# A change to a kernel

A Trainium2 kernel in Tile. Each change is traced through the code before it is run; then its result is given, and at the end why.

## The inputs

From the reference program:

~~~python
D_MODEL = 1024
BATCH = 1
SEQ = 1024
DEPTH = 1
DEC_BATCH = 8
DEC_SEQ = 4
PAST_LEN = 8192
PAGE_SIZE = 128
H_A = 4
DK_A = 128
DV_A = 128
QK_A = H_A * DK_A
VW_A = H_A * DV_A
QKV_W = 2 * QK_A + VW_A
CONV_A = 4
CHUNK_A = 64
H_B = 4
E_B = 128
DV_B = 128
HE_B = H_B * E_B
VW_B = H_B * DV_B
CHUNK_B = 32
D_FF = 2816
CONV_F = 3
EPS = 1e-6
IN_SPLITS = (QK_A, QK_A, VW_A, H_A, H_A, VW_A, HE_B, HE_B, VW_B, VW_B, D_MODEL, D_MODEL)
N_IN = sum(IN_SPLITS)
kernel_name = "gdn_hgrn2_convffn_hybrid_step"
_drawn_inputs = setup_inputs
def setup_inputs(seed: int = 0) -> dict:
    key = jax.random.key(seed)
    ks = jax.random.split(key, 24)
    f32 = jnp.float32
    def nrm(k, shape, scale):
        return jax.random.normal(k, shape, f32) * scale
    dt_init = jnp.exp(jax.random.uniform(ks[10], (DEPTH, H_A), f32, math.log(1e-3), math.log(1e-1)))
    return {
        "x_prompt": nrm(ks[0], (BATCH, SEQ, D_MODEL), 1.0),
        "x_sample": nrm(ks[1], (DEC_BATCH, DEC_SEQ, D_MODEL), 1.0),
        "cache_conv_qkv": nrm(ks[2], (DEPTH, DEC_BATCH, CONV_A - 1, QKV_W), 1.0),
        "state_delta": nrm(ks[3], (DEPTH, DEC_BATCH, H_A, DK_A, DV_A), 0.05),
        "state_hgrn": nrm(ks[4], (DEPTH, DEC_BATCH, H_B, E_B, DV_B), 0.1),
        "cache_ffn_conv": nrm(ks[5], (DEPTH, DEC_BATCH, CONV_F - 1, D_FF), 1.0),
        "g_attn": 1.0 + nrm(ks[6], (DEPTH, D_MODEL), 0.02),
        "w_in": nrm(ks[7], (DEPTH, D_MODEL, N_IN), D_MODEL ** -0.5),
        "w_conv_a": nrm(ks[8], (DEPTH, CONV_A, QKV_W), CONV_A ** -0.5),
        "a_log": jnp.log(jax.random.uniform(ks[9], (DEPTH, H_A), f32, 1.0, 16.0)),
        "dt_bias": dt_init + jnp.log(-jnp.expm1(-dt_init)),
        "g_out_a": 1.0 + nrm(ks[11], (DEPTH, DV_A), 0.02),
        "w_branch_a": nrm(ks[12], (DEPTH, VW_A, D_MODEL), VW_A ** -0.5),
        "lb_logits": nrm(ks[13], (DEPTH + 1, HE_B), 0.5),
        "g_out_b": 1.0 + nrm(ks[14], (DEPTH, DV_B), 0.02),
        "w_branch_b": nrm(ks[15], (DEPTH, VW_B, D_MODEL), VW_B ** -0.5),
        "w_out": nrm(ks[16], (DEPTH, D_MODEL, D_MODEL), D_MODEL ** -0.5),
        "g_ffn": 1.0 + nrm(ks[17], (DEPTH, D_MODEL), 0.02),
        "w_ffn_gate": nrm(ks[18], (DEPTH, D_MODEL, D_FF), D_MODEL ** -0.5),
        "w_ffn_up": nrm(ks[19], (DEPTH, D_MODEL, D_FF), D_MODEL ** -0.5),
        "w_ffn_conv": nrm(ks[20], (DEPTH, CONV_F, D_FF), CONV_F ** -0.5),
        "w_ffn_down": nrm(ks[21], (DEPTH, D_FF, D_MODEL), D_FF ** -0.5),
        "g_final": 1.0 + nrm(ks[22], (D_MODEL,), 0.02),
    }
def setup_inputs(seed=0):
    import zlib
    import numpy as np
    out = dict(_drawn_inputs(seed))
    spreads = {}
    factors = {'g_out_a': 7.301, 'g_out_b': 8.0, 'g_ffn': 2.76, 'g_final': 2.816}
    for name, (base, spread) in spreads.items():
        noise = np.random.default_rng([zlib.crc32(name.encode()), seed]).standard_normal(out[name].shape)
        drawn = base * np.exp(spread * noise) if base else spread * noise
        out[name] = __import__('jax').numpy.asarray(drawn.astype(out[name].dtype))
    for name, factor in factors.items():
        out[name] = (out[name] * factor).astype(out[name].dtype)
    return out
~~~

## The kernel

This version passes the check below. Parts that the changes do not touch are left out, as marked.

~~~python
from contextlib import ExitStack
import concourse.bass as bass
import concourse.tile as tile
from concourse import mybir
from concourse.masks import make_identity
from concourse._compat import with_exitstack
F32 = mybir.dt.float32
F32R = mybir.dt.float32r
BF16 = mybir.dt.bfloat16
U32 = mybir.dt.uint32
U8 = mybir.dt.uint8
AF = mybir.ActivationFunctionType
ALU = mybir.AluOpType
P = 128
D = 1024
KD = D // P
SEQ = 1024
NBAT = 8
STEP = 4
T = SEQ + NBAT * STEP
NT = 9
NC = 8
BW = 352
NB = 3
NG = 4
GW = 256
H = 4
FF = 2816
# ... lines 29 to 34 stand in the diff
@with_exitstack
def hybrid_step(ctx: ExitStack, tc: tile.TileContext, ins, outs):
    nc = tc.nc
    I = ins
    y_p, y_s, cq_p, dl_p, hg_p, fc_p, cq_s, dl_s, hg_s, fc_s = outs
    PSUM = bass.MemoryType.PSUM
    DRAM = bass.MemoryType.DRAM
    const = ctx.enter_context(tc.tile_pool(name="const", bufs=1))
    hbuf = ctx.enter_context(tc.tile_pool(name="hbuf", bufs=1))
    wpool = ctx.enter_context(tc.tile_pool(name="wpool", bufs=2))
    gp = ctx.enter_context(tc.tile_pool(name="gp", bufs=2))
    psd = ctx.enter_context(tc.tile_pool(name="psd", bufs=4, space=PSUM))
    psm = ctx.enter_context(tc.tile_pool(name="psm", bufs=4, space=PSUM))
    dram = ctx.enter_context(tc.tile_pool(name="dram", bufs=1, space=DRAM))
    def PSD(name="pd"):
        return psd.tile([P, 512], F32, name=name, tag="pd")
    def PSM(name="pm"):
        return psm.tile([P, 512], F32, name=name, tag="pm")
    def hslot(i, shape, dt, name):
        return hbuf.tile(shape, dt, name=name, tag=f"h{i}")
    ident = const.tile([P, P], F32, name="ident")
    make_identity(nc, ident)
    pexp = const.tile([P, 2, 9], F32, name="pexp")
    nc.gpsimd.memset(pexp[:, 0, :], -0.5)
    nc.gpsimd.memset(pexp[:, 1, :], 0.5)
    def power(out, in_, which):
        n, w = in_.shape
        nc.gpsimd.tensor_tensor(out, in_, pexp[:n, which, :w], ALU.pow)
    hhi = hslot(0, [P, KD, T], F32R, "hhi")
    hlo = hslot(1, [P, KD, T], F32R, "hlo")
# ... lines 65 to 75 stand in the diff
                w = ap.shape[-1]
                nc.sync.dma_start(out=raw[:, k0:k0 + nk, :w], in_=ap.rearrange("(k p) n -> p k n", p=P))
                k0 += nk
            split(hi[:, :k0, j * P:j * P + w], lo[:, :k0, j * P:j * P + w], raw[:, :k0, :w], eng)
        return hi, lo
    w_in = I["w_in"].rearrange("l k n -> (l k) n")
    def w_in_pair(c0, c1):
        return load_w([[(KD, w_in[:, c:c + P])] for c in (c0, c1) if c is not None])
    def mm3(ps, whi, wlo, xhi, xlo, ks):
        n = len(ks)
        for q, (kw, kx) in enumerate(ks):
            nc.tensor.matmul(ps, whi[:, kw], xhi[:, kx], start=q == 0, stop=False)
            nc.tensor.matmul(ps, whi[:, kw], xlo[:, kx], start=False, stop=False)
            nc.tensor.matmul(ps, wlo[:, kw], xhi[:, kx], start=False, stop=q == n - 1)
    NS = NBAT * STEP
# ... lines 91 to 98 left out
    def proj_cm(W, j, m, evac, src=None):
        hi, lo = W
        xhi, xlo = src or (hhi, hlo)
        for nb in range(NB):
            ps = PSD()
            bs = slice(nb * BW, (nb + 1) * BW)
            mm3(ps[:m, :BW], hi[:, :, j * P:j * P + m], lo[:, :, j * P:j * P + m], xhi[:, :, bs], xlo[:, :, bs],
                [(k, k) for k in range(KD)])
            evac(nb, ps[:m, :BW])
            yield
# ... lines 109 to 132 left out
    def norm(t, xt, g_bc, work, xn, sq=None):
        n = rows(t)
        ss = work.tile([P, 1], F32, name="ss", bufs=4)
        rs = work.tile([P, 1], F32, name="rs", bufs=4)
        nc.scalar.activation((xn if sq is None else sq)[:n], xt[:n], AF.Square, accum_out=ss[:n])
        nc.vector.tensor_scalar(ss[:n], ss[:n], 1.0 / D, EPS, op0=ALU.mult, op1=ALU.add)
        power(rs[:n], ss[:n], 0)
        nc.vector.scalar_tensor_tensor(xn[:n], xt[:n], rs[:n], g_bc[:n], ALU.mult, ALU.mult)
    def to_cm(t, xn, dst):
        n = rows(t)
        for g in range(2):
            ps = PSM()
            pv = ps.rearrange("p (k n) -> p k n", k=4)
            for k in range(4):
                nc.tensor.transpose(out=pv[:, k, :n], in_=xn[:n, (4 * g + k) * P:(4 * g + k + 1) * P],
                                    identity=ident[:n, :n])
            cs = slice(t * P, t * P + n)
            split(dst[0][:, 4 * g:4 * g + 4, cs], dst[1][:, 4 * g:4 * g + 4, cs], pv[:, :, :n])
# ... lines 151 to 161 left out
    def conv_proj(W, j, width, wT, cacheT, out_cache, dst, dst_s, zp, src=None):
        pad = width - 1
        per = pad + STEP
        zw = pad + SEQ + NBAT * per
        z = zp.tile([P, zw], F32, name="z", tag="z")
        zs = z[:, pad + SEQ:].rearrange("p (b t) -> p b t", t=per)
        nc.gpsimd.memset(z[:, 0:pad], 0.0)
        nc.gpsimd.tensor_copy(zs[:, :, 0:pad], cacheT.rearrange("p (b t) -> p b t", t=pad))
        def ev(nb, ps):
            a = nb * BW
            e = min(a + BW, SEQ)
            nc.scalar.copy(out=z[:, pad + a:pad + e], in_=ps[:, :e - a])
            if nb == NB - 1:
                nc.scalar.copy(out=zs[:, :, pad:], in_=ps[:, e - a:].rearrange("p (b t) -> p b t", t=STEP))
        for i, _ in enumerate(proj_cm(W, j, P, ev, src)):
            if i < NB - 1:
                yield
        nc.gpsimd.tensor_copy(out_cache[:, 0:pad], z[:, SEQ:SEQ + pad])
        nc.gpsimd.tensor_copy(out_cache[:, pad:].rearrange("p (b t) -> p b t", t=pad), zs[:, :, STEP:])
        cw = zw - pad
        co = zp.tile([P, cw], F32, name="co", tag="z")
        nc.vector.tensor_scalar(co, z[:, 0:cw], wT[:, 0:1], None, op0=ALU.mult)
        for q in range(1, width):
            nc.vector.scalar_tensor_tensor(co, z[:, q:q + cw], wT[:, q:q + 1], co, ALU.mult, ALU.add)
        nc.scalar.activation(dst, co[:, :SEQ], AF.Silu)
        cs = co[:, cw - NBAT * per:].rearrange("p (b t) -> p b t", t=per)[:, :, pad:]
        nc.scalar.activation(dst_s.rearrange("p (b t) -> p b t", t=STEP), cs, AF.Silu)
        yield
    def store_conv_cache(src, ntile, r, dst_p, dst_s, pool, tag):
        npad = dst_p.shape[0]
        for k0 in range(0, ntile, 4):
            k1 = min(ntile, k0 + 4)
            w = (k1 - k0) * P
            ps = PSM()
            for k in range(k0, k1):
                nc.tensor.transpose(out=ps[:r, (k - k0) * P:(k - k0 + 1) * P], in_=src[:, k, :], identity=ident)
            rowt = pool.tile([r, 4 * P], F32, name="rowt", tag=tag)
# ... lines 199 to 209 stand in the diff
        t = gp.tile([P, T], F32, name="sl")
        yield from conv_proj(W, j, 4, cwT[:, ti, 24:28], cwT[:, ti, 0:24], cout[:, ti, :], t[:, :SEQ],
                             qkv_s[:, kind, h, :], zp or mp)
        nc.scalar.dma_start(out=qkv_d[kind, h], in_=t[:, :SEQ])
        done.add(("qkv", kind, h))
    start = ExitStack()
    ini = start.enter_context(tc.tile_pool(name="init", bufs=1))
    n1 = start.enter_context(tc.tile_pool(name="n1", bufs=3))
    g_bc = ini.tile([P, D], F32, name="g_bc")
    wab = ini.tile([P, KD, 16], F32R, name="wab")
    rab = ini.tile([P, KD, 8], F32, name="rab")
    xts = {}
    def load_x(t):
        xts[t] = n1.tile([P, D], F32, name="xt", bufs=6)
# ... lines 224 to 243 left out
    def ab_block(nb):
        ps = PSD()
        bs = slice(nb * BW, (nb + 1) * BW)
# ... lines 247 to 251 left out
        nc.scalar.copy(out=abT[:, bs], in_=ps[:16, :BW])
    def rowsT(dst, src, n, r):
        for k0 in range(0, n, 512 // r):
            k1 = min(n, k0 + 512 // r)
            ps = PSM()
            for k in range(k0, k1):
                nc.tensor.transpose(out=ps[:, (k - k0) * r:(k - k0 + 1) * r], in_=src[:r, k * P:(k + 1) * P],
                                    identity=ident[:r, :r])
            nc.vector.tensor_copy(dst[:, k0:k1, :], ps[:, :(k1 - k0) * r].rearrange("p (k r) -> p k r", r=r))
    cw = ini.tile([28, 1536], F32, name="cw")
# ... lines 262 to 291 left out
    ald = const.tile([P, 2, H], F32, name="ald")
    nc.sync.dma_start(out=ald[:, 0, :], in_=I["a_log"].broadcast_to([P, H]))
    nc.sync.dma_start(out=ald[:, 1, :], in_=I["dt_bias"].broadcast_to([P, H]))
    cm1(6)
    next(first[1])
# ... lines 297 to 299 left out
    cm1(8)
    ab_block(2)
    for gen in first:
        for _ in gen:
# ... lines 304 to 310 stand in the diff
    for t in range(NT):
        n = rows(t)
        nc.tensor.transpose(out=pv[:n, t, :], in_=abT[:, t * P:t * P + n], identity=ident[:16, :16])
    nc.vector.tensor_copy(ab[:, :NC, :], pv[:, :NC, 0:8])
    nc.vector.tensor_copy(ab[:32, NC, :], pv[:32, NC, 0:8])
# ... lines 316 to 350 stand in the diff
            s = 1 << l
            nb = 64 // s
            v = lmask[:, l, :].rearrange("p (n r) -> p n r", r=s)
            nc.gpsimd.affine_select(out=v, in_=ones[:, :64].rearrange("p (n r) -> p n r", r=s),
                                    pattern=[[-2 * s, nb], [0, s]], compare_op=ALU.is_ge, fill=0.0, base=0,
                                    channel_multiplier=1)
            nc.gpsimd.affine_select(out=v, in_=v, pattern=[[2 * s, nb], [0, s]], compare_op=ALU.is_ge, fill=0.0,
# ... lines 358 to 369 stand in the diff
    nc.vector.tensor_tensor(lmx, le[:, :, 0], le[:, :, 1], ALU.add)
# ... lines 371 to 384 stand in the diff
        u, y, w, a = (uy[:, k] for k in range(4))
        nc.vector.tensor_tensor(a, ab[:, :, 0:4],
                                ald[:, 1, :].rearrange("p (o h) -> p o h", o=1).broadcast_to([P, NT, H]), ALU.add)
        nc.vector.tensor_scalar(w, a, -1.0, None, op0=ALU.mult)
# ... lines 389 to 392 left out
        nc.vector.scalar_tensor_tensor(y, u, 1.0, y, ALU.subtract, ALU.subtract)
        nc.vector.reciprocal(u, u)
        nc.vector.tensor_tensor(y, y, u, ALU.mult)
        nc.vector.tensor_tensor(w, w, y, ALU.subtract)
        nc.vector.tensor_scalar(a, a, 0.0, None, op0=ALU.max)
        nc.vector.tensor_tensor(a, a, w, ALU.add)
        nc.vector.tensor_tensor(gcol, a, nea.rearrange("p (o h) -> p o h", o=1).broadcast_to([P, NT, H]), ALU.mult)
        for h in range(H):
            hs = slice(32 * h, 32 * h + 32)
# ... lines 402 to 408 stand in the diff
        nc.tensor.matmul(ps[:, 0:32], tri, g8, start=True, stop=True)
        nc.tensor.matmul(ps[:, 32:64], ones, g8, start=True, stop=True)
        nc.tensor.matmul(ps[:, 64:96], ones, gm, start=True, stop=True)
        nc.tensor.matmul(ps[:, 96:97], eem_s[:, 1, :], gb_s[:, 0:1], start=True, stop=True)
        nc.scalar.activation(eG, ps[:, 0:32].rearrange("p (t h) -> p t h", h=H), AF.Exp)
        nc.scalar.activation(eGl, ps[:, 32:64].rearrange("p (t h) -> p t h", h=H), AF.Exp)
        nc.scalar.activation(eGl_s, ps[:, 64:96].rearrange("p (h b) -> p h b", b=NBAT), AF.Exp)
        nc.scalar.activation(eG_s[:, 0:1], ps[:, 96:97], AF.Exp)
        nc.vector.tensor_scalar(neG, eG, -1.0, None, op0=ALU.mult)
        nc.vector.tensor_scalar(eG_s[:, 1:2], eG_s[:, 0:1], -1.0, None, op0=ALU.mult)
        yield
    mixp = ctx.enter_context(ExitStack())
    mp = mixp.enter_context(tc.tile_pool(name="mix", bufs=2))
# ... lines 422 to 432 left out
    def act_work(W, j, func, dst, dst_s, key, post=None):
        t = gp.tile([P, T], F32, name="sl")
        def ev(nb, ps):
            a = nb * BW
            e = min(a + BW, SEQ)
            nc.scalar.activation(t[:, a:e], ps[:, :e - a], func)
            if nb == NB - 1:
                nc.scalar.activation(dst_s, ps[:, e - a:], func)
# ... lines 441 to 450 left out
    def f_work(W, j, h):
        def post(t):
# ... lines 453 to 458 left out
    def ib_work():
        for q in range(2):
            hi, lo = w_in_pair(OFF_IB + q * 256, OFF_IB + q * 256 + P)
# ... lines 462 to 489 left out
    def pair(c0, c1, f0, f1):
        W = w_in_pair(c0, c1)
# ... lines 492 to 496 left out
    def head_post(x, o_sb, ss, eps_t, og, ps_cols):
# ... lines 498 to 508 left out
        for p0 in range(0, npair, 4):
            p1 = min(p0 + 4, npair)
            ps = PSM()
            pv = ps[:, :(p1 - p0) * n].rearrange("p (k t) -> p k t", t=n)
# ... lines 513 to 522 left out
        ps = PSM()
        pv = ps[:, :nk * P].rearrange("p (a h b t) -> p a h b t", a=nk, h=H, t=STEP)
# ... lines 525 to 533 left out
        ps = PSM()
# ... lines 535 to 538 left out
        ks = mp.tile([P, 2, P], F32R, name="ksp", tag="sT", bufs=1)
        ks = [ks[:, 0, :], ks[:, 1, :]]
# ... lines 541 to 568 left out
        c0 = 2 * g
# ... lines 570 to 623 left out
        X = os_tile([P, 8, 32], "X")
# ... lines 625 to 705 left out
                t1 = mp.tile([P, H, P], F32, name="t1", bufs=1)
# ... lines 707 to 747 left out
        ps = PSM()
# ... lines 749 to 762 left out
        ps = PSM()
# ... lines 764 to 780 left out
        ps = PSM()
# ... lines 782 to 784 left out
        ps = PSM()
# ... lines 786 to 789 left out
        ps = PSM()
# ... lines 791 to 793 left out
        ps = yield from sample_products(I["state_delta"], qkv_s[:, 0:2], 2)
        yield 0.3
        yv, t1, ut = mp.tile([P, P], F32, name="yv_s", tag="U2_s", bufs=1), T1("t1_s"), T1("ut_s")
# ... lines 797 to 816 left out
        nc.scalar.activation(kk, f, AF.Copy, bias=1.0, scale=-1.0)
# ... lines 818 to 876 left out
    def hgrn_group(g, St, attn):
# ... lines 878 to 897 left out
        for cc in range(2):
# ... lines 899 to 901 left out
            for h in range(H):
                hs = slice(h * P, (h + 1) * P)
                ch = 2 * h + cc
# ... lines 905 to 926 left out
    def hgrn_sample():
# ... lines 928 to 937 left out
        ps = PSM()
        nc.tensor.transpose(out=ps[:, 0:P], in_=kk, identity=ident)
        nc.scalar.copy(out=kgt, in_=ps[:, 0:P])
        ps = yield from sample_products(I["state_hgrn"], qf_s[:, 0:1], 1)
        yield 0.3
        t1 = T1("t1h", "t1_s")
        nc.scalar.copy(out=t1, in_=ps[:, 0:P])
# ... lines 945 to 963 left out
    for _ in decay_beta():
        for _ in range(4):
# ... lines 966 to 978 left out
    def drive(gen, rate=1.0, every=2):
        i = 0
        while True:
# ... lines 982 to 986 left out
            if side and i % every == 0:
                if next(side[0], None) is None:
                    side.pop(0)
    St = None
    side.append(gdn_sample())
    for g in range(NG):
        St = drive(gdn_group(g, St))
    store_conv_cache(cout, 12, 27, cq_p[0, 0], cq_s.rearrange("l b t c -> (l b t) c"), mp, "z")
    side.append(hgrn_sample())
    attn = mp.tile([P, 8, P], F32, name="attn", tag="kvt", bufs=1)
    nc.gpsimd.memset(attn, 0.0)
    St = None
    for g in range(NG):
        St = drive(hgrn_group(g, St, attn))
# ... lines 1001 to 1011 stand in the diff
            fill.step()
            fill.step()
        nc.sync.dma_start(out=raw[:, x * H:(x + 1) * H, a:b], in_=oT_d[x][:, :, a:b].rearrange("h p t -> p h t"))
# ... lines 1015 to 1026 stand in the diff
    rp = rpx.enter_context(tc.tile_pool(name="res", bufs=3))
# ... lines 1028 to 1064 stand in the diff
                res = rp.tile([P, 2, 256], F32, name="res")
# ... lines 1066 to 1072 stand in the diff
                mm_s(ps[:, :256], ms, hi, lo, [(k, k) for k in range(KD)])
# ... lines 1074 to 1139 stand in the diff
            for q in range(2):
                qs = slice(q * 512, (q + 1) * 512)
# ... lines 1142 to 1170 stand in the diff
_OUTS = [(1, 1024, 1024), (8, 4, 1024), (1, 1, 3, 1536), (1, 1, 4, 128, 128), (1, 1, 4, 128, 128), (1, 1, 2, 2816),
         (1, 8, 3, 1536), (1, 8, 4, 128, 128), (1, 8, 4, 128, 128), (1, 8, 2, 2816)]
def kernel(**inputs):
    import numpy as np
# ... lines 1175 to 1178 left out
    for name in _INS:
        a = np.ascontiguousarray(inputs[name])
        arrays[f"in_{name}"] = a
        ins[name] = nc.dram_tensor(f"in_{name}", a.shape, mybir.dt.from_np(a.dtype), kind="ExternalInput").ap()
    for i, shape in enumerate(_OUTS):
        outs.append(nc.dram_tensor(f"out_{i}", shape, F32, kind="ExternalOutput").ap())
# ... lines 1185 to 1188 left out
~~~

## The check

Each version is built for the chip and then run in the instruction-level simulator with its race detector on. The run must end, and the outputs must be finite and agree with the reference within bounds. A version can fail by a data race, a semaphore race, a deadlock, NaN or inf, wrong values, a read of memory that it has not written, or a refusal by the build. The simulator fills memory that was never written with NaN and refuses most reads of bytes that still belong to an earlier tile. Tile gives a tile its slot at its first write; tiles of one tag take their slots in the order in which the code first writes them, while other ready work may be reordered; a deadlock over slots is found when the kernel is built. The race detector takes semaphore waits and drains, with what follows from them, as order. Queue order serves between TensorE's matmuls and transposes, except in the row-tile case below; on another engine it does not order a compute instruction's write after an earlier compute instruction's read, whatever the distance. It also counts as data races, when nothing orders them, two engines on one PSUM bank and 32-partition quadrant, reads included; two matmuls from different row tiles of one tiling mode into one bank and quadrant; and two Pool instructions in which different Q7 cores both read or both write the same 16 partitions, the cores being counted from each operand's start partition. A wait on an engine's compute instruction covers its earlier compute instructions. Most reads of SBUF or PSUM bytes last written under another tensor's name are refused, padding included.

## Change 1, to the kernel above

~~~diff
--- before.py
+++ after.py
@@ -29,6 +29,9 @@
 NFF = FF // P
 EPS = 1e-6
 OFF_Q, OFF_K, OFF_V, OFF_AB, OFF_OGA = 0, 512, 1024, 1536, 1544
+QT = [(0, 256), (256, 512), (512, 784), (784, T)]
+MID = 512
+QW = 272
 OFF_QB, OFF_FB, OFF_IB, OFF_OGB, OFF_GA, OFF_GB = 2056, 2568, 3080, 3592, 4104, 5128
 def rows(t):
     return P if t < NC else NBAT * STEP
@@ -65,11 +68,15 @@
     def split(hi, lo, src, eng=None):
         nc.scalar.copy(out=hi, in_=src)
         (eng or nc.vector).tensor_tensor(lo, src, hi.bitcast(F32), ALU.subtract)
+    def w8(name):
+        return wpool.tile([P, KD, 256], F32R, name=name, tag="w8", bufs=5)
+    def wraw():
+        return wpool.tile([P, KD, P], F32, name="wraw", bufs=4)
     def load_w(parts, eng=None):
-        hi = wpool.tile([P, KD, 256], F32R, name="whi")
-        lo = wpool.tile([P, KD, 256], F32R, name="wlo")
+        hi = w8("whi")
+        lo = w8("wlo")
         for j, half in enumerate(parts):
-            raw = wpool.tile([P, KD, P], F32, name="wraw")
+            raw = wraw()
             k0 = 0
             w = 0
             for nk, ap in half:
@@ -199,11 +206,13 @@
             nc.scalar.copy(out=rowt[:, :w], in_=ps[:r, :w])
             nc.scalar.dma_start(out=dst_p[:, k0 * P:k1 * P], in_=rowt[0:npad, :w])
             nc.scalar.dma_start(out=dst_s[:, k0 * P:k1 * P], in_=rowt[npad:, :w])
-    cwT = const.tile([P, 12, 28], F32, name="cwT")
+    mixc_x = ExitStack()
+    mixc = mixc_x.enter_context(tc.tile_pool(name="mixc", bufs=1))
+    cwT = mixc.tile([P, 12, 28], F32, name="cwT")
     fwT = const.tile([P, NFF, 19], F32, name="fwT")
     lbT = const.tile([P, H, 2], F32, name="lbT")
-    cout = const.tile([P, 12, 27], F32, name="cout")
-    qkv_s = const.tile([P, 3, H, 32], F32, name="qkv_s")
+    cout = mixc.tile([P, 12, 27], F32, name="cout")
+    qkv_s = mixc.tile([P, 3, H, 32], F32, name="qkv_s")
     done = set()
     def qkv_work(W, j, kind, h, zp=None):
         ti = (4, 0, 8)[kind] + h
@@ -304,7 +313,7 @@
             pass
     rowsT(fwT, fw, NFF, 19)
     rowsT(lbT, lr, H, 2)
-    ab = const.tile([P, NT, 8], F32, name="ab")
+    ab = mixc.tile([P, NT, 8], F32, name="ab")
     nc.gpsimd.memset(ab[:, NC, :], 0.0)
     ps = PSM()
     pv = ps[:, :NT * 16].rearrange("p (t c) -> p t c", c=16)
@@ -316,35 +325,35 @@
     nc.vector.tensor_tensor(ab[:, :NC, :], ab[:, :NC, :], pv[:, :NC, 8:16], ALU.add)
     nc.vector.tensor_tensor(ab[:32, NC, :], ab[:32, NC, :], pv[:32, NC, 8:16], ALU.add)
     start.close()
-    ones = const.tile([P, P], F32, name="ones")
+    ones = mixc.tile([P, P], F32, name="ones")
     nc.gpsimd.memset(ones, 1.0)
-    eem = const.tile([P, 2, P], F32, name="eem")
+    eem = mixc.tile([P, 2, P], F32, name="eem")
     for k in range(2):
         nc.gpsimd.affine_select(out=eem[:, k, :], in_=ones, pattern=[[1, P]], compare_op=ALU.is_ge, fill=0.0,
                                 base=k - 1, channel_multiplier=-1)
     tri = eem[:, 1, :]
-    slow = const.tile([P, P], F32, name="slow")
+    slow = mixc.tile([P, P], F32, name="slow")
     nc.gpsimd.affine_select(out=slow, in_=ones, pattern=[[-1, P]], compare_op=ALU.is_ge, fill=0.0,
                             base=-1, channel_multiplier=1)
     NBLK = P // STEP
-    bm = const.tile([P, NBLK, STEP], F32, name="bm")
+    bm = mixc.tile([P, NBLK, STEP], F32, name="bm")
     nc.gpsimd.affine_select(out=bm, in_=ones.rearrange("p (b t) -> p b t", t=STEP), pattern=[[-STEP, NBLK], [0, STEP]],
                             compare_op=ALU.is_ge, fill=0.0, base=0, channel_multiplier=1)
     nc.gpsimd.affine_select(out=bm, in_=bm, pattern=[[STEP, NBLK], [0, STEP]], compare_op=ALU.is_ge,
                             fill=0.0, base=STEP - 1, channel_multiplier=-1)
     bmf = bm.rearrange("p b t -> p (b t)")
-    m96 = const.tile([96, NBAT], F32, name="m96")
+    m96 = mixc.tile([96, NBAT], F32, name="m96")
     for i in range(3):
         nc.gpsimd.tensor_copy(m96[32 * i:32 * i + 32, :], bm[32 * i:32 * i + 32, NBAT * i:NBAT * (i + 1), 0])
-    eem_s = const.tile([P, 2, P], F32, name="eem_s")
+    eem_s = mixc.tile([P, 2, P], F32, name="eem_s")
     for k in range(2):
         nc.gpsimd.tensor_tensor(eem_s[:, k, :], eem[:, k, :], bmf, ALU.mult)
-    slow_s = const.tile([P, P], F32, name="slow_s")
+    slow_s = mixc.tile([P, P], F32, name="slow_s")
     nc.gpsimd.tensor_tensor(slow_s, slow, bmf, ALU.mult)
-    last_s = const.tile([P, NBLK, STEP], F32, name="last_s")
+    last_s = mixc.tile([P, NBLK, STEP], F32, name="last_s")
     nc.gpsimd.memset(last_s, 0.0)
     nc.gpsimd.tensor_copy(last_s[:, :, STEP - 1], bm[:, :, STEP - 1])
-    lmask_u = const.tile([P, 5, 64], U8, name="lmask_u")
+    lmask_u = mixc.tile([P, 5, 64], U8, name="lmask_u")
     with tc.tile_pool(name="lm", bufs=1) as lmp:
         lmask = lmp.tile([P, 5, 64], F32, name="lmask")
         for l in range(5):
@@ -358,12 +367,12 @@
                                     base=s - 1, channel_multiplier=-1)
         nc.gpsimd.tensor_copy(lmask_u, lmask)
     ident_u = ident.bitcast(U32)
-    nea = const.tile([P, H], F32, name="nea")
+    nea = mixc.tile([P, H], F32, name="nea")
     nc.scalar.activation(nea, ald[:, 0, :], AF.Exp)
     nc.vector.tensor_scalar(nea, nea, -1.0, None, op0=ALU.mult)
-    lb = const.tile([P, 2, H], F32, name="lb")
-    lmx = const.tile([P, H], F32, name="lmx")
-    le = const.tile([P, H, 2], F32, name="le")
+    lb = mixc.tile([P, 2, H], F32, name="lb")
+    lmx = mixc.tile([P, H], F32, name="lmx")
+    le = mixc.tile([P, H, 2], F32, name="le")
     nc.vector.tensor_tensor(lmx, lbT[:, :, 0], lbT[:, :, 1], ALU.max)
     nc.vector.tensor_tensor(le, lbT, lmx.rearrange("p (h o) -> p h o", o=1).broadcast_to([P, H, 2]), ALU.subtract)
     nc.scalar.activation(le, le, AF.Exp)
@@ -371,14 +380,14 @@
     nc.vector.reciprocal(lmx, lmx)
     nc.vector.tensor_tensor(lb[:, 0, :], le[:, :, 0], lmx, ALU.mult)
     nc.vector.tensor_scalar(lb[:, 1, :], lb[:, 0, :], -1.0, 1.0, op0=ALU.mult, op1=ALU.add)
-    gcol = const.tile([P, NT, H], F32, name="gcol")
-    beta = const.tile([P, NT, H], F32, name="beta")
-    eG = const.tile([P, NC, H], F32, name="eG")
-    neG = const.tile([P, NC, H], F32, name="neG")
-    eGl = const.tile([P, NC, H], F32, name="eGl")
-    eGl_s = const.tile([P, H, NBAT], F32, name="eGl_s")
-    gb_s = const.tile([P, 2], F32, name="gb_s")
-    eG_s = const.tile([P, 2], F32, name="eG_s")
+    gcol = mixc.tile([P, NT, H], F32, name="gcol")
+    beta = mixc.tile([P, NT, H], F32, name="beta")
+    eG = mixc.tile([P, NC, H], F32, name="eG")
+    neG = mixc.tile([P, NC, H], F32, name="neG")
+    eGl = mixc.tile([P, NC, H], F32, name="eGl")
+    eGl_s = mixc.tile([P, H, NBAT], F32, name="eGl_s")
+    gb_s = mixc.tile([P, 2], F32, name="gb_s")
+    eG_s = mixc.tile([P, 2], F32, name="eG_s")
     def decay_beta():
         nc.scalar.activation(beta, ab[:, :, 4:8], AF.Sigmoid)
         uy = mp.tile([P, 4, NT, H], F32, name="uy", tag="z")
@@ -402,7 +411,7 @@
             nc.scalar.dma_start(out=gb_s[hs, 0:1], in_=gcol[:32, NC, h:h + 1])
             nc.scalar.dma_start(out=gb_s[hs, 1:2], in_=beta[:32, NC, h:h + 1])
         yield
-        gm = const.tile([P, NBLK], F32, name="gm")
+        gm = mixc.tile([P, NBLK], F32, name="gm")
         nc.vector.tensor_scalar(gm, bm[:, :, 0], gb_s[:, 0:1], None, op0=ALU.mult)
         ps = PSM()
         g8 = gcol[:, :NC, :].rearrange("p t h -> p (t h)")
@@ -1001,11 +1010,14 @@
     for gen in side:
         drive(gen)
     mixp.close()
+    mixc_x.close()
+    x1_d = dram.tile([T, D], F32, name="x1_d")
+    act_d = dram.tile([NFF, P, T], F32, name="act_d")
     post = ctx.enter_context(tc.tile_pool(name="post", bufs=1))
-    mhi = post.tile([P, KD, T], F32R, name="mhi", tag="m0")
+    mA = post.tile([P, 2, KD, 2 * QW], F32R, name="mA", tag="mA")
     x1s = post.tile([32, D], F32, name="x1s")
     nc.sync.dma_start(out=x1s, in_=x_rows(NC))
-    raw = post.tile([P, 2 * H, T], F32, name="raw", tag="m1")
+    raw = post.tile([P, 2 * H, T], F32, name="raw", tag="mB")
     last = (NG - 1) * GW
     for x, a, b in ((0, 0, T), (1, 0, last), (1, last, T)):
         if a:
@@ -1015,12 +1027,14 @@
     fill.drain()
     ohi = hslot(0, [P, 2 * H, T], F32R, "ohi")
     olo = hslot(1, [P, 2 * H, T], F32R, "olo")
-    for nb in range(NB):
-        bs = slice(nb * BW, (nb + 1) * BW)
-        w = 2 if nb else 1
+    for i, (b0, b1) in enumerate(QT):
+        bs = slice(b0, b1)
+        w = 2 if i else 1
         for h in range(0, 2 * H, w):
             split(ohi[:, h:h + w, bs], olo[:, h:h + w, bs], raw[:, h:h + w, bs])
-    mlo = post.tile([P, KD, T], F32R, name="mlo", tag="m1")
+    mB = post.tile([P, 2, KD, 2 * QW], F32R, name="mB", tag="mB")
+    def mcols(part, ks, t0, t1):
+        return mA[:, part, ks, t0:t1] if t1 <= MID else mB[:, part, ks, t0 - MID:t1 - MID]
     wba = I["w_branch_a"].rearrange("l k n -> (l k) n")
     wbb = I["w_branch_b"].rearrange("l k n -> (l k) n")
     rpx = ExitStack()
@@ -1028,37 +1042,153 @@
     with tc.tile_pool(name="br", bufs=1) as bp:
         for d0 in range(0, KD, 2):
             hi, lo = load_w([[(H, wba[:, d * P:(d + 1) * P]), (H, wbb[:, d * P:(d + 1) * P])] for d in (d0, d0 + 1)])
-            for nb in range(NB):
-                bs = slice(nb * BW, (nb + 1) * BW)
+            ds = slice(d0, d0 + 2)
+            for b0, b1 in QT:
+                bs = slice(b0, b1)
+                n = b1 - b0
                 sga = gp.tile([P, T], F32, name="sga", tag="sl")
-                sgb = bp.tile([P, 2, BW], F32, name="sgb")
-                sgs = (sga[:, :2 * BW].rearrange("p (d t) -> p d t", t=BW), sgb)
+                sgb = bp.tile([P, 2, QW], F32, name="sgb")
+                sgs = (sga[:, :2 * n].rearrange("p (d t) -> p d t", t=n), sgb[:, :, :n])
                 for x in range(2):
                     nc.sync.dma_start(out=sgs[x], in_=sg_d[x][d0:d0 + 2, :, bs].rearrange("d p t -> p d t"))
                 for x in range(2):
                     for j in range(2):
                         js = slice(j * P, (j + 1) * P)
                         ps = PSD()
-                        mm3(ps[:, :BW], hi[:, :, js], lo[:, :, js], ohi[:, :, bs], olo[:, :, bs],
+                        mm3(ps[:, :n], hi[:, :, js], lo[:, :, js], ohi[:, :, bs], olo[:, :, bs],
                             [(x * H + k, x * H + k) for k in range(H)])
-                        nc.vector.tensor_tensor(sgs[x][:, j], ps[:, :BW], sgs[x][:, j], ALU.mult)
-                nc.vector.tensor_tensor(sgs[0], sgs[0], sgb, ALU.add)
-                split(mhi[:, d0:d0 + 2, bs], mlo[:, d0:d0 + 2, bs], sgs[0])
-    x1 = hslot(0, [P, NC, D], F32, "x1")
-    tmp = hslot(1, [P, 8, D], F32, "tmp")
-    g2 = tmp[:, 0, :]
-    nc.scalar.dma_start(out=g2, in_=I["g_ffn"].broadcast_to([P, D]))
+                        nc.vector.tensor_tensor(sgs[x][:, j], ps[:, :n], sgs[x][:, j], ALU.mult)
+                nc.vector.tensor_tensor(sgs[0], sgs[0], sgs[1], ALU.add)
+                split(mcols(0, ds, b0, b1), mcols(1, ds, b0, b1), sgs[0])
+    HK = KD // 2
+    def wino_weights(w, f0):
+        r0, r1 = wraw(), wraw()
+        for r, f in ((r0, f0), (r1, f0 + 1)):
+            nc.sync.dma_start(out=r, in_=w[:, f * P:(f + 1) * P].rearrange("(k p) n -> p k n", p=P))
+        out = []
+        def group(src, n):
+            t = w8("wg").rearrange("p a b -> p (a b)").rearrange("p (s k n) -> p s k n", s=2, n=P)
+            split(t[:, 0, :n], t[:, 1, :n], src)
+            out.append(t)
+        a11, a12, a21, a22 = r0[:, :HK], r0[:, HK:], r1[:, :HK], r1[:, HK:]
+        def pair_tile(name):
+            t = gp.tile([P, T], F32, name=name, tag="sl")
+            return t[:, :KD * P].rearrange("p (k n) -> p k n", n=P)
+        yield out
+        s12 = pair_tile("s12")
+        nc.gpsimd.tensor_tensor(s12[:, HK:], a21, a22, ALU.add)
+        nc.gpsimd.tensor_tensor(s12[:, :HK], s12[:, HK:], a11, ALU.subtract)
+        group(r0, KD)
+        yield
+        s34 = pair_tile("s34")
+        nc.gpsimd.tensor_tensor(s34[:, :HK], a11, a21, ALU.subtract)
+        nc.gpsimd.tensor_tensor(s34[:, HK:], a12, s12[:, :HK], ALU.subtract)
+        group(s12, KD)
+        yield
+        group(s34, KD)
+        yield
+        group(a22, HK)
+        yield
+    WOF = ((0, 0), (1, 0), (1, HK), (2, 0), (0, HK), (2, HK), (3, 0))
+    def wino(W, X, n, gt, steps, c11, c12, c21, c22):
+        banks = [PSD(f"x{i}") for i in range(4)]
+        x1, x6, x5, x7 = (b[:, :n] for b in banks)
+        def mm(i, ps, start):
+            g, k0 = WOF[i]
+            hi, lo = X[i]
+            for k in range(HK):
+                w = W[g][:, :, k0 + k]
+                nc.tensor.matmul(ps, w[:, 0], hi[:, k], start=start and k == 0, stop=False, skip_group_check=True)
+                nc.tensor.matmul(ps, w[:, 0], lo[:, k], start=False, stop=False, skip_group_check=True)
+                nc.tensor.matmul(ps, w[:, 1], hi[:, k], start=False, stop=k == HK - 1, skip_group_check=True)
+        def tmp(name):
+            return gt.tile([P, QW], F32, name=name)[:, :n]
+        mm(0, x1, True)
+        m1 = tmp("m1")
+        nc.scalar.copy(out=m1, in_=x1)
+        mm(1, x6, True)
+        u2 = tmp("u2")
+        nc.vector.tensor_tensor(u2, m1, x6, ALU.add)
+        next(steps, None)
+        mm(2, x5, True)
+        m5 = tmp("m5")
+        nc.scalar.copy(out=m5, in_=x5)
+        mm(3, x7, True)
+        u3 = tmp("u3")
+        nc.vector.tensor_tensor(u3, u2, x7, ALU.add)
+        c22(u3, m5)
+        mm(4, x1, False)
+        c11(x1)
+        next(steps, None)
+        mm(5, x5, False)
+        c12(u2, x5)
+        next(steps, None)
+        mm(6, x7, False)
+        c21(u2, x7)
+        next(steps, None)
+    F0 = hslot(0, [P, KD * T], F32, "F0")
+    x1 = F0[:, :NC * D].rearrange("p (t d) -> p t d", d=D)
+    hT = hslot(1, [P, KD * T], F32, "hT")
+    hA = hT[:, :KD * MID].rearrange("p (k t) -> p k t", k=KD)
+    hB = hT[:, KD * MID:].rearrange("p (k t) -> p k t", k=KD)
     def x1t(t):
         return x1[:, t, :] if t < NC else x1s
     msp = rpx.enter_context(tc.tile_pool(name="msp", bufs=1))
+    g2 = msp.tile([P, D], F32, name="g2")
+    nc.scalar.dma_start(out=g2, in_=I["g_ffn"].broadcast_to([P, D]))
     ms = msp.tile([P, KD, 2 * NS], F32R, name="ms")
-    nc.scalar.copy(out=ms[:, :, 0:NS], in_=mhi[:, :, SEQ:].bitcast(F32))
-    nc.scalar.copy(out=ms[:, :, NS:], in_=mlo[:, :, SEQ:].bitcast(F32))
+    nc.scalar.copy(out=ms[:, :, 0:NS], in_=mB[:, 0, :, MID:].bitcast(F32))
+    nc.scalar.copy(out=ms[:, :, NS:], in_=mB[:, 1, :, MID:].bitcast(F32))
     w_out = I["w_out"].rearrange("l k n -> (l k) n")
     xr = I["x_prompt"].rearrange("b (t p) d -> p (b t) d", p=P)
+    wg = I["w_ffn_gate"].rearrange("l k n -> (l k) n")
+    wu = I["w_ffn_up"].rearrange("l k n -> (l k) n")
+    wd = I["w_ffn_down"].rearrange("l k n -> (l k) n")
+    def norm2(t):
+        n = rows(t)
+        sq = gp.tile([P, T], F32, name="sq", tag="sl")[:, :D]
+        xt = x1t(t)
+        nc.scalar.dma_start(out=x1_d[t * P:t * P + n, :], in_=xt[:n])
+        norm(t, xt, g2, const, xt, sq)
+    def to_raw(t):
+        n = rows(t)
+        dst, c0 = (hA, t * P) if t * P < MID else (hB, t * P - MID)
+        for g in range(2):
+            ps = PSM()
+            pv = ps.rearrange("p (k n) -> p k n", k=4)
+            for k in range(4):
+                nc.tensor.transpose(out=pv[:, k, :n], in_=x1t(t)[:n, (4 * g + k) * P:(4 * g + k + 1) * P],
+                                    identity=ident[:n, :n])
+            nc.scalar.copy(out=dst[:, 4 * g:4 * g + 4, c0:c0 + n], in_=pv[:, :, :n])
+    def wino_acts(src, n, tb, ops):
+        b11, b12, b21, b22 = (src[:, k:k + HK, c:c + n] for k in (0, HK) for c in (0, n))
+        t1, t2, t4 = (tb[:, i * HK * n:(i + 1) * HK * n].rearrange("p (k t) -> p k t", t=n) for i in range(3))
+        split(*ops[0], b11)
+        nc.vector.tensor_tensor(t1, b12, b11, ALU.subtract)
+        nc.vector.tensor_tensor(t2, b22, t1, ALU.subtract)
+        yield
+        split(*ops[1], t2)
+        nc.gpsimd.tensor_tensor(b12, b22, b12, ALU.subtract)
+        yield
+        split(*ops[2], t1)
+        nc.gpsimd.tensor_tensor(t4, b21, t2, ALU.subtract)
+        yield
+        split(*ops[3], b12)
+        yield
+        split(*ops[4], b21)
+        yield
+        split(*ops[5], b22)
+        yield
+        split(*ops[6], t4)
+        yield
+    def first_weights():
+        g = wino_weights(wg, 0)
+        return next(g), g
     for q in range(4):
         hi, lo = load_w([[(KD, w_out[:, c:c + P])] for c in (q * 256, q * 256 + P)])
         qs = slice(q * 256, (q + 1) * 256)
+        if q == 3:
+            Wn, gen_n = first_weights()
         for t in range(NT):
             n = rows(t)
             if t % 2 == 0 and t < NC:
@@ -1066,7 +1196,8 @@
                 nc.sync.dma_start(out=res, in_=xr[:, t:t + 2, qs])
             ps = PSD()
             if t < NC:
-                mm3(ps[:, :256], mhi[:, :, t * P:t * P + n], mlo[:, :, t * P:t * P + n], hi, lo,
+                ks = slice(0, KD)
+                mm3(ps[:, :256], mcols(0, ks, t * P, t * P + n), mcols(1, ks, t * P, t * P + n), hi, lo,
                     [(k, k) for k in range(KD)])
                 nc.vector.tensor_tensor(x1[:, t, qs], res[:, t % 2], ps[:, :256], ALU.add)
             else:
@@ -1074,66 +1205,183 @@
                 for r in range(2):
                     nc.vector.tensor_tensor(x1s[:, qs], x1s[:, qs], ps[r * NS:(r + 1) * NS, :256], ALU.add)
             if q == 3:
-                norm(t, x1t(t), g2, const, tmp[:, 1 + t % 6, :])
-                if t >= 3:
-                    to_cm(t - 3, tmp[:, 1 + (t - 3) % 6, :], (mhi, mlo))
+                norm2(t)
+                if 3 <= t < 7:
+                    to_raw(t - 3)
+                if t in (4, 5):
+                    next(gen_n)
+                if t == 6:
+                    o1 = post.tile([P, 2, KD, 2 * QW], F32R, name="o1", tag="mA")
+                    o1 = o1.rearrange("p a k t -> p (a k t)").rearrange("p (i s k t) -> p i s k t", i=4, s=2, k=HK)
+                    opsA = [(o1[:, i, 0, :, :256], o1[:, i, 1, :, :256]) for i in range(4)]
+                    opsA += [None] * 3
+                    genA = wino_acts(hA, 256, hT[:, KD * MID:], opsA)
+                    for _ in range(2):
+                        next(genA)
+    for _ in range(2):
+        next(genA)
+    o2 = post.tile([P, 2, KD, 2 * QW], F32R, name="o2", tag="mB")
+    o2 = o2.rearrange("p a k t -> p (a k t)").rearrange("p (i s k t) -> p i s k t", i=4, s=2, k=HK)
+    for i in range(3):
+        opsA[4 + i] = (o2[:, i, 0, :, :256], o2[:, i, 1, :, :256])
+    opsB = [((o1 if i < 4 else o2)[:, i % 4, 0, :, :], (o1 if i < 4 else o2)[:, i % 4, 1, :, :]) for i in range(7)]
     rpx.close()
-    wg = I["w_ffn_gate"].rearrange("l k n -> (l k) n")
-    wu = I["w_ffn_up"].rearrange("l k n -> (l k) n")
-    wd = I["w_ffn_down"].rearrange("l k n -> (l k) n")
-    fp = ctx.enter_context(tc.tile_pool(name="ff", bufs=2))
-    fout = fp.tile([P, NFF, 18], F32, name="fout", bufs=1)
+    fpx = ExitStack()
+    fp = fpx.enter_context(tc.tile_pool(name="ff", bufs=1, reuse_waits="tile"))
+    gt = fpx.enter_context(tc.tile_pool(name="gt", bufs=2, reuse_waits="tile"))
+    fout = fp.tile([P, NFF, 18], F32, name="fout")
+    zc = fp.tile([P, NFF, 2], F32, name="zc")
+    ZW = 2 + MID + NBAT * 6
     NCH = NFF // 2
-    last = {}
+    def room(o, n):
+        return F0[:, o:o + n]
+    zb = [room(i * 2 * ZW, 2 * ZW).rearrange("p (f t) -> p f t", f=2) for i in range(2)]
+    co = room(4 * ZW, 2 * ZW).rearrange("p (f t) -> p f t", f=2)
+    gab = [room(6 * ZW + i * 4 * QW, 2 * 2 * QW).rearrange("p (f t) -> p f t", f=2) for i in range(2)]
+    HB = 2 * 2 * QW
+    gab = [room(6 * ZW + i * HB, HB).rearrange("p (f t) -> p f t", f=2) for i in range(2)]
+    ab_ = [room(6 * ZW + (2 + i) * HB, HB).rearrange("p (f t) -> p f t", f=2) for i in range(2)]
+    def gate(f0, half, X, W, steps, ga, z):
+        n = (256, QW)[half]
+        w = 2 * n
+        ns = 0 if half == 0 else NS
+        np_ = n - ns
+        zs = z[:, :, 2 + MID:].rearrange("p f (b t) -> p f b t", t=6)
+        if half == 0:
+            nc.gpsimd.memset(z[:, :, 0:2], 0.0)
+        else:
+            nc.gpsimd.tensor_copy(z[:, :, 0:2], zc[:, f0:f0 + 2, :])
+            for f in range(2):
+                nc.gpsimd.tensor_copy(zs[:, f, :, 0:2], fwT[:, f0 + f, 0:16].rearrange("p (b t) -> p b t", t=2))
+        def q2(f, op):
+            op(z[:, f, 2 + n:2 + n + np_], slice(0, np_), None)
+            if ns:
+                op(zs[:, f, :, 2:], slice(np_, n), STEP)
+        def cut(a, c, t):
+            a = a[:, c]
+            return a if t is None else a.rearrange("p (b t) -> p b t", t=t)
+        wino(W, X, n, gt, steps,
+             lambda x: nc.scalar.copy(out=z[:, 0, 2:2 + n], in_=x),
+             lambda u, x: q2(0, lambda o, c, t: nc.vector.tensor_tensor(o, cut(u, c, t), cut(x, c, t), ALU.add)),
+             lambda u, x: nc.vector.tensor_tensor(z[:, 1, 2:2 + n], u, x, ALU.add),
+             lambda u, m: q2(1, lambda o, c, t: nc.gpsimd.tensor_tensor(o, cut(u, c, t), cut(m, c, t), ALU.add)))
+        if half == 0:
+            nc.gpsimd.tensor_copy(zc[:, f0:f0 + 2, :], z[:, :, MID:MID + 2])
+        else:
+            nc.gpsimd.tensor_copy(fout[:, f0:f0 + 2, 0:2], z[:, :, MID:MID + 2])
+            for f in range(2):
+                nc.gpsimd.tensor_copy(fout[:, f0 + f, 2:].rearrange("p (b t) -> p b t", t=2), zs[:, f, :, STEP:])
+        cw = MID if half == 0 else ZW - 2
+        for f in range(2):
+            wT = fwT[:, f0 + f, 16:19]
+            nc.scalar.activation(co[:, f, :cw], z[:, f, 0:cw], AF.Copy, scale=wT[:, 0:1])
+            for q in (1, 2):
+                nc.vector.scalar_tensor_tensor(co[:, f, :cw], z[:, f, q:q + cw], wT[:, q:q + 1], co[:, f, :cw],
+                                               ALU.mult, ALU.add)
+        nc.scalar.activation(ga[:, :, :MID], co[:, :, :MID], AF.Silu)
+        if ns:
+            for f in range(2):
+                cs = co[:, f, MID:cw].rearrange("p (b t) -> p b t", t=6)[:, :, 2:]
+                nc.scalar.activation(ga[:, f, MID:].rearrange("p (b t) -> p b t", t=STEP), cs, AF.Silu)
+    def up(f0, half, X, W, steps, ga, a):
+        n = (256, QW)[half]
+        w = 2 * n
+        t0 = half * MID
+        wino(W, X, n, gt, steps,
+             lambda x: nc.vector.tensor_tensor(a[:, 0, :n], x, ga[:, 0, :n], ALU.mult),
+             lambda u, x: nc.vector.tensor_tensor(a[:, 0, n:w], u, x, ALU.add),
+             lambda u, x: nc.vector.tensor_tensor(a[:, 1, :n], u, x, ALU.add),
+             lambda u, m: nc.gpsimd.tensor_tensor(a[:, 1, n:w], u, m, ALU.add))
+        nc.vector.tensor_tensor(a[:, 0, n:w], a[:, 0, n:w], ga[:, 0, n:w], ALU.mult)
+        nc.vector.tensor_tensor(a[:, 1, :w], a[:, 1, :w], ga[:, 1, :w], ALU.mult)
+        nc.scalar.dma_start(out=act_d[f0:f0 + 2, :, t0:t0 + w].rearrange("f p t -> p f t"), in_=a[:, :, :w])
+    todo = [(half, f0, k) for half in range(2) for f0 in range(0, NFF, 2) for k in range(2)]
+    for _ in gen_n:
+        pass
+    queue = []
+    def fetch(i):
+        if i < len(todo):
+            g = wino_weights((wg, wu)[todo[i][2]], todo[i][1])
+            queue.append((next(g), g))
+    fetch(1)
+    W = Wn
+    late = []
+    for i, (half, f0, k) in enumerate(todo):
+        fetch(i + 2)
+        Wnext, gn = queue.pop(0) if queue else (None, iter(()))
+        if i == 0:
+            def mixed(gn):
+                for _ in genA:
+                    pass
+                next(gn)
+                to_raw(4)
+                yield
+                to_raw(5)
+                next(gn)
+                yield
+                to_raw(6)
+                next(gn)
+                yield
+                to_raw(7)
+                to_raw(8)
+                next(gn)
+                yield
+            gn = mixed(gn)
+        elif half == 0 and i == NCH * 2 - 1:
+            genB = wino_acts(hB, QW, hT[:, :KD * MID], opsB)
+            def mixedB(gn):
+                next(gn)
+                yield
+                next(genB)
+                next(genB)
+                next(gn)
+                yield
+                next(genB)
+                next(gn)
+                yield
+                next(genB)
+                next(gn)
+                yield
+            gn = mixedB(gn)
+        X = opsA if half == 0 else opsB
+        n2 = (i // 2) % 2
+        if k == 0:
+            gate(f0, half, X, W, gn, gab[n2], zb[n2])
+        else:
+            up(f0, half, X, W, gn, gab[n2], ab_[n2])
+        if half == 0 and i == NCH * 2 - 1:
+            for _ in genB:
+                pass
+        W = Wnext
+    store_conv_cache(fout, NFF, 18, fc_p[0, 0], fc_s.rearrange("l b t c -> (l b t) c"), gt, "rowt")
+    fpx.close()
+    fp = ctx.enter_context(tc.tile_pool(name="ffd", bufs=2, reuse_waits="tile"))
+    acc = hslot(0, [P, KD * T], F32, "acc")
+    x1 = acc[:, :NC * D].rearrange("p (t d) -> p t d", d=D)
+    act = hslot(1, [P, 8 * T], F32R, "act")
+    ahi = act[:, :4 * (T + NS)].rearrange("p (k t) -> p k t", k=4)
+    alo = act[:, 4 * (T + NS):].rearrange("p (k t) -> p k t", k=4)
+    fin = {}
     def load_down(f0):
-        hi = wpool.tile([P, KD, 256], F32R, name="whi")
-        lo = wpool.tile([P, KD, 256], F32R, name="wlo")
+        hi = w8("whi")
+        lo = w8("wlo")
         hv = hi.rearrange("p a b -> p (a b)").rearrange("p (k n) -> p k n", n=D)
         lv = lo.rearrange("p a b -> p (a b)").rearrange("p (k n) -> p k n", n=D)
         for k in range(2):
-            raw = wpool.tile([P, KD, P], F32, name="wraw")
-            rv = raw.rearrange("p a b -> p (a b)")
+            rv = wraw().rearrange("p a b -> p (a b)")
             nc.sync.dma_start(out=rv, in_=wd[(f0 + k) * P:(f0 + k + 1) * P, :])
             split(hv[:, k, :], lv[:, k, :], rv)
         return hv, lv
-    def gate_up(ch):
-        f0 = 2 * ch
-        Wg = load_w([[(KD, wg[:, f * P:(f + 1) * P])] for f in (f0, f0 + 1)])
-        ga = [gp.tile([P, T], F32, name="ga", tag="sl") for _ in range(2)]
-        gens = [conv_proj(Wg, j, 3, fwT[:, f0 + j, 16:19], fwT[:, f0 + j, 0:16], fout[:, f0 + j, :], ga[j][:, :SEQ],
-                          ga[j][:, SEQ:], fp, (mhi, mlo)) for j in range(2)]
-        if ch == 0:
-            next(gens[0])
-            next(gens[0])
-            for t in range(NT - 3, NT):
-                to_cm(t, tmp[:, 1 + t % 6, :], (mhi, mlo))
-        for gen in gens:
-            for _ in gen:
-                pass
-        if ch == 0:
-            act = hslot(1, [P, 8 * T], F32R, "act")
-            last["act"] = (act[:, :4 * (T + NS)].rearrange("p (k t) -> p k t", k=4),
-                           act[:, 4 * (T + NS):].rearrange("p (k t) -> p k t", k=4))
-        ahi, alo = last["act"]
-        Wu = load_w([[(KD, wu[:, f * P:(f + 1) * P])] for f in (f0, f0 + 1)])
+    def load_act(ch):
         s0 = 2 * (ch % 2)
-        for j in range(2):
-            a = ga[j]
-            def ev(nb, ps):
-                bs = slice(nb * BW, (nb + 1) * BW)
-                nc.vector.tensor_tensor(a[:, bs], ps, a[:, bs], ALU.mult)
-                e = min(bs.stop, SEQ)
-                nc.scalar.copy(out=ahi[:, s0 + j, bs], in_=a[:, bs])
-                nc.vector.tensor_tensor(alo[:, s0 + j, bs.start:e], a[:, bs.start:e],
-                                        ahi[:, s0 + j, bs.start:e].bitcast(F32), ALU.subtract)
-                if nb == NB - 1:
-                    nc.vector.tensor_tensor(ahi[:, s0 + j, T:], a[:, e:], ahi[:, s0 + j, e:T].bitcast(F32), ALU.subtract)
-            for _ in proj_cm(Wu, j, P, ev, (mhi, mlo)):
-                pass
-    def down(ch):
-        ahi, alo = last["act"]
+        r = fp.tile([P, 2, T], F32, name="ra")
+        nc.sync.dma_start(out=r, in_=act_d[2 * ch:2 * ch + 2].rearrange("f p t -> p f t"))
+        nc.scalar.copy(out=ahi[:, s0:s0 + 2, :T], in_=r)
+        hv = ahi[:, s0:s0 + 2].bitcast(F32)
+        nc.vector.tensor_tensor(alo[:, s0:s0 + 2, :SEQ], r[:, :, :SEQ], hv[:, :, :SEQ], ALU.subtract)
+        nc.vector.tensor_tensor(ahi[:, s0:s0 + 2, T:], r[:, :, SEQ:], hv[:, :, SEQ:T], ALU.subtract)
+    def down(ch, dh, dl):
         s0 = 2 * (ch % 2)
-        dh, dl = load_down(2 * ch)
         for t in [NC] + list(range(NC)):
             n = rows(t)
             ts = slice(t * P, t * P + n)
@@ -1142,29 +1390,40 @@
                 ps = PSD()
                 if t < NC:
                     mm3(ps, ahi[:, s0:s0 + 2, ts], alo[:, s0:s0 + 2, ts], dh[:, :, qs], dl[:, :, qs], [(0, 0), (1, 1)])
-                    nc.vector.tensor_tensor(x1[:, t, qs], x1[:, t, qs], ps, ALU.add)
+                    if ch:
+                        nc.vector.tensor_tensor(x1[:, t, qs], x1[:, t, qs], ps, ALU.add)
+                    else:
+                        nc.scalar.copy(out=x1[:, t, qs], in_=ps)
                 else:
                     mm_s(ps, ahi[:, s0:s0 + 2, SEQ:], dh[:, :, qs], dl[:, :, qs], [(0, 0), (1, 1)])
                     for r in range(2):
                         nc.vector.tensor_tensor(x1s[:, qs], x1s[:, qs], ps[r * NS:(r + 1) * NS], ALU.add)
+            if 1 <= ch <= 4 and t < NC and t // 2 == ch - 1:
+                nc.gpsimd.tensor_tensor(x1[:, t, :], x1[:, t, :], x1r[:, t, :D], ALU.add)
             if ch == NCH - 1:
-                yt = last["y"][:, t, :D] if t < NC else gp.tile([P, T], F32, name="yts", tag="sl")[:, :D]
-                norm(t, x1t(t), last["g"], const, yt, last["sq"][:, t % NC, :D])
+                yt = fin["y"][:, t, :D] if t < NC else gp.tile([P, T], F32, name="yts", tag="sl")[:, :D]
+                norm(t, x1t2(t), fin["g"], const, yt, fin["sq"][:, t % 4, :D])
                 dst = y_p.rearrange("b s d -> (b s) d")[t * P:(t + 1) * P, :] if t < NC else \
                     y_s.rearrange("b s d -> (b s) d")
                 nc.sync.dma_start(out=dst, in_=yt[:n])
-    gate_up(0)
+    def x1t2(t):
+        return x1[:, t, :] if t < NC else x1s
+    nc.sync.dma_start(out=x1s, in_=x1_d[SEQ:, :])
+    x1r = post.tile([P, KD, 2 * 2 * QW], F32, name="x1r", tag="mA")
+    nc.sync.dma_start(out=x1r[:, :, :D], in_=x1_d[:SEQ, :].rearrange("(t p) d -> p t d", p=P))
+    fin["sq"] = post.tile([P, KD, 2 * 2 * QW], F32, name="sq", tag="mB")
+    fin["g"] = fin["sq"][:, 4, :D]
+    nc.scalar.dma_start(out=fin["g"], in_=I["g_final"].rearrange("(o d) -> o d", o=1).broadcast_to([P, D]))
+    Wd = load_down(0)
+    load_act(0)
     for ch in range(NCH):
         if ch + 1 < NCH:
-            gate_up(ch + 1)
+            Wn = load_down(2 * ch + 2)
+            load_act(ch + 1)
         else:
-            store_conv_cache(fout, NFF, 18, fc_p[0, 0], fc_s.rearrange("l b t c -> (l b t) c"), fp, "z")
-            g_bc = fp.tile([P, D], F32, name="g_bc3", tag="z")
-            nc.scalar.dma_start(out=g_bc, in_=I["g_final"].rearrange("(o d) -> o d", o=1).broadcast_to([P, D]))
-            last["g"] = g_bc
-            last["y"] = post.tile([P, KD, T], F32, name="y", tag="m0")
-            last["sq"] = post.tile([P, KD, T], F32, name="sq", tag="m1")
-        down(ch)
+            fin["y"] = post.tile([P, KD, 2 * 2 * QW], F32, name="y", tag="mA")
+        down(ch, *Wd)
+        Wd = Wn
 _INS = ["x_prompt", "x_sample", "cache_conv_qkv", "state_delta", "state_hgrn", "cache_ffn_conv", "g_attn", "w_in",
         "w_conv_a", "a_log", "dt_bias", "g_out_a", "w_branch_a", "lb_logits", "g_out_b", "w_branch_b", "w_out",
         "g_ffn", "w_ffn_gate", "w_ffn_up", "w_ffn_conv", "w_ffn_down", "g_final"]
~~~

### Trace

1. Hunks in order.
- Constants QT, MID, QW.
- `w8` (one tag, 5 slots) and `wraw` (4 slots) replace whi/wlo/wraw at 2 each.
- Many const tiles move to pool `mixc`, closed after `mixp`.
- DRAM tiles `x1_d` and `act_d` are new. `mA`/`mB` replace mhi/mlo, and `raw` takes tag mB.
- The branch loop runs over QT.
- `wino_weights`, `wino`, `wino_acts`, `norm2` and `to_raw` are new. F0 (h0) holds x1 and later the z, co, ga and a rooms; hT (h1) holds hA/hB.
- The gate/up loop covers 44 items on 4 `psd` banks. The down phase follows with acc, act, x1r, sq and y.

2. Algebra. The weights give S2=a21+a22-a11, S1, S3=a11-a21 and S4=a12-S2. The activations give T1=b12-b11, T2=b22-T1, T3=b22-b12 and t4=b21-T2, which is the negative of the usual T4. `WOF` pairs a11·b11, S2·T2, S1·T1, S3·T3, a12·b21, S4·b22, a22·t4. Then c11=P1+P2, c12=u2+(P5+P3), c22=u2+P7+m5, and c21=u2+(P7+a22·t4). The flipped sign matches the addition, so all four blocks are right.

3. Does `mm(4, x1, False)` accumulate after the read of x1? The Trainium skill's PSUM page says that a matmul without `first_mm` adds where the bit is set, and that another bank's start does not clear it. x1, x6, x5 and x7 are separate full banks. The copy to m1 lies between the two groups and is a tracked read. Closed.

4. Are w8 slots short? The current item holds 4 groups and the next takes slot 5 after mm(1). After mm(4), `group(s12)` takes g1, whose last read is mm(2). After mm(5), `group(s34)` takes g0 (last read mm(4)). After mm(6), a22 takes g2 (last read mm(5)). For q=3, hi and lo plus two groups make 4; the third takes the fifth slot, and the fourth takes lo after t=8. No cycle.

5. wraw: `fetch(i+2)` needs two slots while item i+1 holds two. Item i's pair was last read at the fourth `next` of wino i-1. Initially q=3's two raws and item 0's two make four, and `for _ in gen_n` finishes before item 2 is fetched. Tag "sl": at t=5, s12 is held and sq5 is already finished, so s34 gets that slot. At t=6 sq takes s12's slot. Two suffice.

6. Queue. At i=0 the queue is [1,2] and 1 is popped. At i=42 item 43 is popped, and at i=43 an empty iterator is paired with `next(steps, None)`. `mixed` and `mixedB` each yield four times, matching wino's four steps.

7. hA/hB timing. At t=6 `to_raw(3)` has filled hA, and mA's last reader is t=3, so o1 may take tag mA. genA's temporaries use 3·4·256=3072 words of hB's 4352. `to_raw(4)` comes after genA is exhausted in `mixed`, hence after t4 was split, and before mm(4). o2 takes mB after its last reader at t=7 and after `ms` was copied. genB uses 3264 words of hA's 4096. It overwrites ops 0 and 1 after mm(4), op 2 after mm(5), op 3 after mm(6), and the rest after `up`. Each overwrite follows its last reader.

8. F0 rooms. ZW=562: zb 0..2248, co ..3372, gab ..5548, ab_ ..7724, of 8448. At i=0, z overlies x1 rows 0 and 1, already transposed. gab[0] reaches row 4 (from 4096), but it is written after `wino`, when `to_raw(4)` to `to_raw(8)` have run. The unnormalised rows were sent to `x1_d` before the in-place norm. The reload of x1s and x1r reads all 1056 rows of `x1_d`, all stored.

9. Convolution. Half 0 writes z 2..514 and cw=512. Half 1 has n=272, np_=240, so tokens end at 2+272+240=514 and the sample area is 514..562. co is 560 wide, and `co[MID:cw]`, step 6, from 2 gives 514+6b+t, which is the right output. zc carries tokens 510 and 511. Both cache columns and zs are written first, so no gap is read. GpSimd touches only SBUF here.

10. Down phase. acc is written by copy at ch=0. x1r is added once per t, at ch 1 to 4, with t//2 = ch-1. `g` sits in row 4 of sq while squares use rows 0..3. y takes tag mA after x1r's reads. The w8 use is 4 of 5. ahi is 4·1088=4352 words and alo 4·1024=4096, in all 8448.

11. Pools. start lies inside mixc and closes first, then mixp, then mixc. The printed uses of moved tiles end before that. The bodies of remaining `fill` work are partly left out.

12. Space, in bytes. hbuf 2·33792=67584; w8 40960; wraw 16384; sl 8448; post 2·34816+4096=73728. Sum 207104. The ffd pool adds 2·8448=16896, giving 224000. const (ident 512, pexp 72 padded to 96, fwT 1672 padded to 1696, lbT, ga_c, ald, ss and rs slots) adds about 2.6 KB, giving about 226.6 KB. The fp/gt phase adds 1600+192+8704+4096=14592, giving 221696 plus const.
   Against 229376 active bytes this fits by about 2.7 KB. Against the SBUF page's roughly 208 KiB after the descriptor scratch it does not, by about 13 KB. The kernel issues no printed GpSimd DMA, and the lines that create `nc` (1175 to 1178) are left out, so the scratch size is not visible. The mix phase also grows by 16384, and its total cannot be formed.
   The base post phase sums to about 212.0 KB, which fits either limit, so the passing code does not decide it. Moving about 10.5 KB out of const is just what fitting the larger limit needs.

13. Weighing. Algebra, slots, timing and first writes close. The riskiest new access is z and gab over x1 in F0, closed by `to_raw(4)`..`to_raw(8)` inside `mixed`. The open item is the SBUF total, where a reserved scratch would mean a refused build. The forecast is a narrow pass, with the build's space check as the main alternative.

Verdict before the run: it passes the check (chance of passing: 60 in 100).

### Result

The version passed the check. It also gave the right result on a Trainium2 chip.

## Why change 1 passed

A near version read memory that it had not written, or went out of bounds:

~~~text
RuntimeError: Attempt to read data for sbuf tensor hT_9116 (id: 594) accessed memory that's potentially conflicting with
  - olo_8010 (line 57, id: 543)
~~~

From that version to this one:

~~~diff
--- before.py
+++ after.py
@@ -1312,24 +1312,20 @@
         if i == 0:
             def mixed(gn):
-                for _ in range(2):
-                    next(genA)
+                for _ in genA:
+                    pass
+                next(gn)
+                to_raw(4)
+                yield
+                to_raw(5)
                 next(gn)
                 yield
-                next(genA)
+                to_raw(6)
                 next(gn)
                 yield
-                next(gn)
-                yield
+                to_raw(7)
+                to_raw(8)
                 next(gn)
                 yield
             gn = mixed(gn)
-        elif i == 1:
-            def mixed1(gn):
-                for t in (4, 5, 6, 7, 8):
-                    to_raw(t)
-                    if t < 8:
-                        next(gn)
-                        yield
-            gn = mixed1(gn)
         elif half == 0 and i == NCH * 2 - 1:
             genB = wino_acts(hB, QW, hT[:, :KD * MID], opsB)
~~~

The change overlays several lifetimes on `hT`, and the easiest place to break is the generator that fills `hB`. `genB` reads all 544 columns of `hB`, so `to_raw(4)` to `to_raw(8)` must all run first. `wino` advances its `steps` exactly four times, so only code before a fourth `yield` runs.

Here `mixed` has four yields, and `to_raw(7)` and `to_raw(8)` stand before the last. The line `for _ in genA:` empties `genA` first, so its temporaries in `hT[:, KD * MID:]` are dead before `to_raw(4)` writes there.

The near version's `mixed1` yielded after each of tiles 4 to 7, so four advances stopped at tile 7 and `to_raw(8)` never ran. So columns 512 to 543 of `hB`, the sample tokens, were never filled. In k rows 0 to 4 they lie within the 3072 words that `genA`'s temporaries had written under `hT`. In rows 5 to 7 they kept bytes last written as `olo`, the earlier tile of the same `hslot(1, ...)`. The message names `hT` and `olo`; the reader is `genB`, the only printed reader of `hB`, whose `b22` spans k rows 4 to 7 and columns 272 to 543. The rule, a refused read of another tensor's bytes, comes from the stated check and the message.

The near version also ran those transposes during item 1, after item 0 had written `gab[0]` (words 3372 to 4459) over part of `x1` row 4. That would give wrong values; not run separately. In this version every `to_raw` is issued before the first `ga` write.

The trace in hindsight. Steps 6 to 8 decided it: `mixed` has four yields to match `wino`'s four advances, `genA` is exhausted before `to_raw(4)`, and `gab[0]` is written after all five transposes. The trace did not spell out that `to_raw(8)` must precede the fourth yield, which is exactly what the near version broke.

The open doubt was step 12. Its sums recount to 207104 and 224000 bytes before const, and the pass settles that the build accepts this footprint. How much scratch is reserved still rests on the left-out lines that create `nc`. The mix phase total, which could not be formed, also fitted. Step 11 rested partly on left-out `fill` bodies, and the pass shows no use of a moved tile that the check refuses.

To carry over. When work is interleaved through a generator, count how often the consumer advances it: code after the last reached `yield` never runs. Then check that every column a later stage reads was written, and that each source row is read before its room is reused.
